# A change to a kernel

A Trainium2 kernel in raw Bass. Each change is traced through the code before it is run; then its result is given, and at the end why.

## The inputs

From the reference program:

~~~python
D_MODEL = 1024
BATCH = 1
SEQ = 128
DEPTH = 2
DEC_BATCH = 1
DEC_SEQ = 512
PAST_LEN = 128
GRID_W = 64
HY_W = 256
HY_ORDER = 2
N_BANDS = 8
POS_EMB = 1 + 2 * N_BANDS
FILT_HID = 64
N_HEADS = 8
Q_LORA = 256
KV_LORA = 128
NOPE_DIM = 64
ROPE_DIM = 32
V_DIM = 64
ROPE_BASE = 10000.0
Q_BLOCK = 128
FN_GROUPS = 4
FN_GROUP_W = 64
FN_W = FN_GROUPS * FN_GROUP_W
N_BRANCH = 3
D_FF = 2816
EPS = 1e-6
IN_COLS = 3 * HY_W + Q_LORA + KV_LORA + ROPE_DIM + FN_W + N_BRANCH * D_MODEL
kernel_name = 'hybrid_hyena_mla_fnet_diffusion_step'
_drawn_inputs = setup_inputs
def setup_inputs(seed: int = 0) -> dict:
    key = jax.random.key(seed)
    ks = jax.random.split(key, 32)
    f32 = jnp.float32
    def nrm(k, shape, scale=1.0):
        return jax.random.normal(k, shape, f32) * scale
    D = D_MODEL
    return {
        'x_prompt': nrm(ks[0], (BATCH, SEQ, D)),
        'x_sample': nrm(ks[1], (DEC_BATCH, DEC_SEQ, D)),
        'cache_ckv': nrm(ks[2], (DEC_BATCH, DEPTH, PAST_LEN, KV_LORA)),
        'cache_krope': nrm(ks[3], (DEC_BATCH, DEPTH, PAST_LEN, ROPE_DIM)),
        'c': nrm(ks[4], (DEC_BATCH, D)),
        'c_ctx': nrm(ks[5], (D,)),
        'w_ada': nrm(ks[6], (DEPTH, D, 9 * D), 0.5 * D ** -0.5),
        'b_ada': nrm(ks[7], (DEPTH, 9 * D), 0.01),
        'norm_g': 1.0 + nrm(ks[8], (DEPTH, 3, D), 0.05),
        'w_ffn_up': nrm(ks[9], (DEPTH, 2, D, 2 * D_FF), D ** -0.5),
        'w_ffn_down': nrm(ks[10], (DEPTH, 2, D_FF, D), D_FF ** -0.5),
        'w_in': nrm(ks[11], (DEPTH, D, IN_COLS), D ** -0.5),
        'hy_conv_w': nrm(ks[12], (DEPTH, 3, 3 * HY_W), 3 ** -0.5),
        'hy_conv_b': nrm(ks[13], (DEPTH, 3 * HY_W), 0.01),
        'hy_filt_w1': nrm(ks[14], (DEPTH, POS_EMB, FILT_HID), POS_EMB ** -0.5),
        'hy_filt_b1': nrm(ks[15], (DEPTH, FILT_HID), 0.1),
        'hy_filt_w2': nrm(ks[16], (DEPTH, FILT_HID, FILT_HID), FILT_HID ** -0.5),
        'hy_filt_b2': nrm(ks[17], (DEPTH, FILT_HID), 0.1),
        'hy_filt_w3': nrm(ks[18], (DEPTH, FILT_HID, 2 * HY_ORDER * HY_W), FILT_HID ** -0.5),
        'hy_skip': nrm(ks[19], (DEPTH, HY_ORDER, HY_W), 0.5),
        'w_hy_out': nrm(ks[20], (DEPTH, HY_W, D), HY_W ** -0.5),
        'q_norm_g': 1.0 + nrm(ks[21], (DEPTH, Q_LORA), 0.05),
        'w_qb': nrm(ks[22], (DEPTH, Q_LORA, N_HEADS * (NOPE_DIM + ROPE_DIM)), Q_LORA ** -0.5),
        'kv_norm_g': 1.0 + nrm(ks[23], (DEPTH, KV_LORA), 0.05),
        'w_kvb': nrm(ks[24], (DEPTH, KV_LORA, N_HEADS * (NOPE_DIM + V_DIM)), KV_LORA ** -0.5),
        'w_mla_o': nrm(ks[25], (DEPTH, N_HEADS * V_DIM, D), (N_HEADS * V_DIM) ** -0.5),
        'w_fnet': nrm(ks[26], (DEPTH, FN_W, D), FN_W ** -0.5),
        'w_out': nrm(ks[27], (DEPTH, D, D), D ** -0.5),
        'final_g': 1.0 + nrm(ks[28], (D,), 0.05),
    }
def setup_inputs(seed=0):
    import zlib
    import numpy as np
    out = dict(_drawn_inputs(seed))
    spreads = {}
    factors = {'cache_ckv': 8.0,
     'cache_krope': 8.0,
     'b_ada': 3.813,
     'hy_conv_b': 23.735,
     'hy_filt_b1': 6.957,
     'hy_filt_b2': 5.897,
     'q_norm_g': 8.0}
    for name, (base, spread) in spreads.items():
        noise = np.random.default_rng([zlib.crc32(name.encode()), seed]).standard_normal(out[name].shape)
        drawn = base * np.exp(spread * noise) if base else spread * noise
        out[name] = __import__('jax').numpy.asarray(drawn.astype(out[name].dtype))
    for name, factor in factors.items():
        out[name] = (out[name] * factor).astype(out[name].dtype)
    return out
~~~

## The kernel

This version passes the check below. Parts that the changes do not touch are left out, as marked.

~~~python
import math
from contextlib import ExitStack
from itertools import accumulate
import numpy as np
import concourse.bass as bass
import concourse.mybir as mybir
F32 = mybir.dt.float32
F32R = mybir.dt.float32r
ALU = mybir.AluOpType
ACT = mybir.ActivationFunctionType
AX = mybir.AxisListType
P = 128
D = 1024
KT = D // P
# ... lines 15 to 22 left out
HEADS = 8
NOPE, ROPE, VD = 64, 32, 64
# ... lines 25 to 58 left out
LAYER_KINDS = FFN_KINDS + ["mix"] * 6 + ["kept"] * 10 + (["heads"] + ["gate"] * 3) * 4 + ["proj"] * 4 + ["out"] * 4 + FFN_KINDS
# ... lines 60 to 65 left out
TABLE_OF = {KINDS.index("kept", LAYER_AT[l]) + i: t for l in range(DEPTH) for i, t in enumerate(TABLE_ORDER)}
PREPARE_OF = dict(zip([p for p, kind in enumerate(KINDS) if kind == "prepare"], PREPARED.values()))
PROJ_AT = [KINDS.index("proj", LAYER_AT[l]) for l in range(DEPTH)]
ROUNDED = list(accumulate(kind != "kept" for kind in KINDS))
# ... lines 70 to 76 stand in the diff
ADA_STEP = with_tables(ADA_LAYER, 0) + ADA_LAYER
def walk(n, first=False, last=False):
    steps = [(i, j) for i in range(n) for j in range(2)]
    if first:
# ... lines 81 to 84 left out
def turn_of(n, first=False):
    return [(i, 1 if first and i in (1, 2) else 0) for i in range(n)]
def head_order():
# ... lines 88 to 103 left out
    done, first, fills, out, busy = {}, {}, 0, [], []
    for at, (what, n) in enumerate(order):
        if what == "F":
            panel = fills // 8 // 3 * 4 + 1 + fills // 8 % 3
            first.setdefault(panel, at)
            done[panel] = at
            fills += 1
        elif what == "Q" and n % 2 == 0:
            first[n // 2 * 4] = at
        elif what == "V":
            done[n * 4] = at
        elif what == "P":
            busy.append((order.index(("T", 5 * n + 3)), at))
    rounds, splits, last = {}, {}, 0
    for panel in range(2, 18):
        last = max(last, done.get(panel - 3, -2) + ROUND_LAG)
# ... lines 120 to 122 left out
        assert last + 3 < first.get(panel, len(order) + 9)
        rounds.setdefault(min(last, len(order) - 1), []).append(panel)
# ... lines 125 to 128 left out
        assert split < first.get(panel, len(order) + 9)
        splits.setdefault(min(split, len(order) - 1), []).append(panel)
    fills = 0
    for at, (what, n) in enumerate(order):
        out.append((what, fills if what == "F" else n))
        fills += what == "F"
        out += [("R", panel) for panel in rounds.get(at, [])] + [("L", panel) for panel in splits.get(at, [])]
    assert fills == 2 * 2 * 24
    return out
# ... lines 138 to 148 stand in the diff
FILTERS += [step for f in range(5) for step in (("forward", 0, f), ("channels", f))] + [("low_sums",)]
TURNS = [("turn", 0), ("channels", 0), ("channels", 1), ("forward", 0, 0), ("channels", 2), ("forward", 0, 1)]
# ... lines 151 to 157 left out
    def __call__(self, sem, k=1):
# ... lines 159 to 162 left out
def program(nc, x, w_ada, w_up, w_down, w_mix, w_qkv, w_gate, w_proj, w_out, tables, small, cst_in, cvec, feats, par,
            w_first, c_cols, y_out, ckv_out, krope_out):
    ctx = ExitStack()
    with ctx:
        def sem(name):
            return ctx.enter_context(nc.semaphore(name))
        base = (nc.sbuf_base + 63) // 64 * 64
        def place(at, *specs):
            out = []
            for name, shape, dt in specs:
                out.append(nc.alloc_sbuf_tensor_at(name, shape, dt, offset=at))
                at += 4 * int(np.prod(shape[1:]))
                at = (at + 31) // 32 * 32
            return out, at
        (h, raw, whi), at = place(base, ("h", [P, KT, T], F32), ("raw", [P, SLOTS, PANEL], F32), ("whi", [P, SLOTS, PANEL], F32R))
        (wlo,), _ = place(base + 4 * KT * T, ("wlo", [P, SLOTS, PANEL], F32R))
        SM0 = at
        (smh, sml, cs_t, pr, ada, gm), at = place(
# ... lines 181 to 189 left out
        N0 = at
        (nh, nl), at = place(N0, ("n_hi", [P, KT, T], F32R), ("n_lo", [P, KT, T], F32R))
        W0 = at
# ... lines 193 to 199 stand in the diff
        (fqp,), _ = place(X0 + 4 * (16 * P + 20 * HYW + NSM), ("freq_pairs", [P, 2, 2, 2 * HYW], F32))
        (mz0, mz20, mk0, mr0), _ = place(
            W0, ("start_sin_h", [P, T], F32), ("start_sin_z", [P, T], F32), ("start_sin_k", [P, T], F32), ("start_sin_r", [P, T], F32))
        ada_rows = pieces[0:2, 0, :]
        (asd0, fqo), _ = place(W0, ("start_taps_abs", [P, 2, 2 * HYW], F32), ("freq_out", [P, 2, 2 * HYW], F32))
        (hid20, ab0), _ = place(base + 4 * KT * T + 4 * (2 * SLOTS - 1) * PANEL,
                                ("start_filter_hidden", [P, T], F32), ("start_abs_taps0", [P, 5, HYW], F32))
        (ft0,), _ = place(base + 4 * KT * T + 4 * (2 * SLOTS - 1) * PANEL + 4 * T, ("start_features", [P, T], F32))
        (qa, kvr, krr), A0 = place(W0, ("q_low", [P, 2, T], F32), ("kv_low", [P, T], F32), ("k_rope_h2", [P, T], F32))
        (qnh, qnl), _ = place(W0, ("qn_hi", [P, 2, T], F32R), ("qn_lo", [P, 2, T], F32R))
# ... lines 210 to 213 left out
        (hid2,), _ = place(H0, ("filter_hidden", [P, T], F32))
# ... lines 215 to 218 left out
        (fnh,), _ = place(X0, ("fnet_in_hi", [P, 2, T], F32R))
        (fah, fal), _ = place(N0, ("fnet_mid_hi", [P, 5, 512], F32R), ("fnet_mid_lo", [P, 5, 512], F32R))
        (fnl,), _ = place(XL, ("fnet_in_lo", [P, 2, T], F32R))
        (mz, mz2), _ = place(X0 + 6 * XT, ("sin_h", [P, T], F32), ("sin_z", [P, T], F32))
        (mk, mr), _ = place(XL + 6 * XT, ("sin_k", [P, T], F32), ("sin_r", [P, T], F32))
        (ab,), _ = place(X0 + 6 * XT, ("abs_taps", [P, 5, HYW], F32))
        (sd,), _ = place(XL + 6 * XT, ("taps", [P, 2, 2 * HYW], F32))
        (asd,), _ = place(X0 + 2 * XT, ("taps_abs", [P, 2, 2 * HYW], F32))
        (fh0, fl0), _ = place(base, ("filter0_hi", [P, 5, 2 * HYW], F32R), ("filter0_lo", [P, 5, 2 * HYW], F32R))
        (fh1, fl1, fq0, fq1), _ = place(
            N0, ("filter1_hi", [P, 5, 2 * HYW], F32R), ("filter1_lo", [P, 5, 2 * HYW], F32R),
            ("filter0_freq", [P, 5, 2 * HYW], F32), ("filter1_freq", [P, 5, 2 * HYW], F32))
        fhs, fls, fqs = (fh0, fh1), (fl0, fl1), (fq0, fq1)
        (uh, ul, art), _ = place(base, ("u_hi", [P, 5, HYW], F32R), ("u_lo", [P, 5, HYW], F32R), ("att_scaled", [P, 3, T], F32))
        (yh,), _ = place(X0 + 2 * XT, ("spec_hi", [P, 10, HYW], F32R))
        (yl,), _ = place(XL + 2 * XT, ("spec_lo", [P, 10, HYW], F32R))
        (asq_q,), _ = place(X0 + 6 * XT, ("att_sq_q", [P, 2, T], F32))
        (asq_kv,), _ = place(XL + 6 * XT, ("att_sq_kv", [P, T], F32))
        (krt0,), _ = place(XL, ("k_rope_tmp", [P, TL], F32))
        (pth, ptl), _ = place(base, ("probs_t_hi", [P, 5, TL], F32R), ("probs_t_lo", [P, 5, TL], F32R))
        (vh, vl, krt), _ = place(SM0, ("v_hi", [P, KEYS], F32R), ("v_lo", [P, KEYS], F32R), ("q_rope_tmp", [P, TL], F32))
# ... lines 240 to 242 left out
        (qh,), _ = place(X0 + 6 * XT, ("q_hi", [P, 2, T], F32R))
        (ql,), _ = place(XL + 6 * XT, ("q_lo", [P, 2, T], F32R))
        gate_out, _ = place(CS0, ("gate_out0", [P, T], F32), ("gate_out1", [P, T], F32))
        (pch, pcl), _ = place(PR0 + 4000, ("ctx_probs_hi", [P, TC], F32R), ("ctx_probs_lo", [P, TC], F32R))
        khs, kls = (kh, kh1), (kl, kl1)
        assert max(end1, end2, end3, end4) <= nc.sbuf_usable_end
        (gb, yc, prod), _ = place(W0, ("gates", [P, 3, 3, T], F32), ("mixed", [P, 2, T], F32), ("branch", [P, T], F32))
        tps = ctx.enter_context(nc.psum_tensor("tile_psum", [P, 2, 2, 512], F32))
        mps = ctx.enter_context(nc.psum_tensor("misc_psum", [P, 2, 2, 512], F32))
# ... lines 252 to 264 left out
        ccs = lrs
        junk = tn[:, :, :].rearrange("p a t -> p (a t)")[:, 0:D]
        def probs(n):
            return prm("w3", 0, T) if n % 3 == 2 else pm[:, n % 3, :]
        def smat(ap, at, n=P):
# ... lines 270 to 276 stand in the diff
        tile_done = [sem(f"tile_done{s}") for s in range(2)]
        tile_free = [sem(f"tile_free{s}") for s in range(2)]
        misc_done = [sem(f"misc_done{s}") for s in range(2)]
        misc_free = [sem(f"misc_free{s}") for s in range(2)]
        dve_own = sem("dve_own")
# ... lines 282 to 291 left out
        back = [sem(f"n_back{half}") for half in range(2)]
# ... lines 293 to 331 left out
            def tile(self):
                s, self.tiles = self.tiles % 2, self.tiles + 1
                return Slot(s, tile_done[s], tile_free[s], self.due)
# ... lines 335 to 339 left out
        def _(pe):
# ... lines 341 to 358 left out
            def panel():
# ... lines 360 to 370 left out
            def tile():
                return taken(slots.tile()).s
# ... lines 373 to 384 left out
            def gemm(p, b0, hi, lo, k0, n, each=None, low=False):
# ... lines 386 to 397 left out
                ins.then_inc(t.done, 1)
# ... lines 399 to 412 left out
            def pair(i, j, n, hi, lo, each=None, mid=None):
# ... lines 414 to 431 left out
                ins.then_inc(t.done, 1)
# ... lines 433 to 440 left out
            def spread(j):
# ... lines 442 to 446 left out
                ins.then_inc(m.done, 1)
# ... lines 448 to 457 left out
            def end(steps, n, hi, lo):
                for i, j in steps[-6:]:
                    early = (i, j) == (1, 1)
# ... lines 461 to 492 left out
            def mlp(n, features, hidden):
                if n == 0:
                    pe.wait_ge(feat_in, due(feat_in, 16))
                    pe.wait_ge(par_in, due(par_in, 16))
                    filter_mlp(prm("w1"), features, 17)
                else:
                    pe.wait_ge(sin_out, due(sin_out))
                    filter_mlp(prm("w2"), hidden, FHID, P)
                    due(sin_out)
            def raw_taps(o, t, hidden):
                if (o, t) == (0, 0):
                    pe.wait_ge(hid_on, due(hid_on))
                m = misc()
                pe.matmul(mps[:, m, 0, :], hidden[:, t * P:(t + 1) * P], prm("w3", o * 512, (o + 1) * 512), start=True, stop=True)\
                    .then_inc(misc_done[m], 1)
            def l1_norms(ab):
                pe.wait_ge(abs_ready, due(abs_ready, 5))
                m = misc()
                for c in range(2):
                    for g, ts in enumerate((range(4), range(4, 5))):
                        at_ = 2 * (2 * c + g)
                        for t in ts:
                            ins = pe.matmul(mps[:, m, 0, at_:at_ + 2], ab[:, t, c * P:(c + 1) * P], ones[:, 0:2],
                                            start=t == ts[0], stop=t == ts[-1])
                ins.then_inc(misc_done[m], 1)
            def first_filter(o, f):
# ... lines 519 to 524 left out
                for odd in range(2 if f < 4 else 1):
                    for part, sm in enumerate((SM_C, SM_S)):
# ... lines 527 to 530 left out
                                ins = pe.matmul(out, tb0[:, part, t, f * P:(f + 1) * P], sd0[:, o, t, a:a + HYW],
                                                start=t == 2 * odd, stop=t == 2 * odd + 1)
                        else:
# ... lines 534 to 553 stand in the diff
            def first_sums():
                token_sums(0)
# ... lines 556 to 562 stand in the diff
            spread(0)
            spread(1)
            for l in range(DEPTH):
                ffn(l == 0)
                begin(walk(6, first=True), from_norm(), False, KT, nh, nl)
                def taps(o, t):
                    raw_taps(o, t, hid2)
                def norms(o):
                    l1_norms(ab)
                for i in range(3, 6):
                    p = panel_hi()
                    gemm(p, 0, nh, nl, 0, KT, None, True)
                    if l and i < 5:
                        mlp(i - 3, ft, mz)
                    elif l:
                        taps(0, 2)
                        taps(0, 3)
                    gemm(p, KT, nh, nl, 0, KT)
                    if l and i == 4:
                        taps(0, 0)
                        taps(0, 1)
                if l:
                    taps(0, 4)
# ... lines 586 to 606 left out
                def to_channels_lo(p, part, ts, w_of):
                    panel_lo(p)
                    for c in range(2):
# ... lines 610 to 612 left out
                        if part == 1:
                            ins.then_inc(ts[c].done, 1)
# ... lines 615 to 618 left out
                def channels(t):
# ... lines 620 to 624 left out
                    ins.then_inc(m.done, 1)
# ... lines 626 to 641 left out
                def to_freq(o, f, m, ps, hi, lo, cols):
# ... lines 643 to 656 left out
                    ins.then_inc(m.done, 1)
                def filter_(o, f):
# ... lines 659 to 675 left out
                    ins.then_inc(m.done, 1)
                def combine(o, f):
# ... lines 678 to 696 left out
                def low_sums():
# ... lines 698 to 704 left out
                    ins.then_inc(m.done, 1)
# ... lines 706 to 723 left out
                keys, vals, turned = [None] * HEADS, None, None
# ... lines 725 to 742 left out
                for what, n in HEAD_ORDER:
                    h_, qt = n // 5, n % 5
                    s = panel0 + n // 2 * 4
                    if what == "Q":
# ... lines 747 to 753 left out
                        ins.then_inc(t.done, 1)
                    elif what == "K":
                        keys[n] = m = taken(slots.misc())
                        ks = [slice(0, KEYS // 2), slice(KEYS // 2, KEYS)]
                        mm3([mps[:, m.s, j, 0:KEYS // 2] for j in range(2)], blk(s, 4 + n % 2),
                            [(ckh[:, j], ckl[:, j]) for j in ks], True, True).then_inc(m.done, 1)
                    elif what == "V":
# ... lines 761 to 766 left out
                        ins.then_inc(m.done, 1)
# ... lines 768 to 781 left out
                    elif what == "T":
                        turned = t = taken(slots.head_tile())
# ... lines 784 to 786 left out
                        ins.then_inc(t.done, 1)
                    elif what == "P":
# ... lines 789 to 795 left out
                        mm3([tps[:, t.s, 1, 0:TC]], (vh[:, TL:T], vl[:, TL:T]), [(pch[:, :], pcl[:, :])], True, True)\
                            .then_inc(t.done, 1)
# ... lines 798 to 817 left out
        def _(sp):
            due = Due()
            at, tiles_in = [0], [0]
            def ada_load(n):
                for _ in range(n):
                    t = tiles_in[0]
                    if t == DEPTH * ADA_TILES:
                        return
                    tiles_in[0] += 1
                    if t < ADA_DOTS:
                        if t >= 4:
                            sp.wait_ge(ada_used, t - 3)
                        sp.dma_start(early[:, t % 4, :], w_ada[t]).then_inc(early_in[t % 4], 16)
                    elif t < ADA_EARLY:
                        pass
                    else:
                        sp.wait_ge(ada_used, t - 1)
                        sp.dma_start(adaw[:, t % 2, :], w_ada[t]).then_inc(ada_in[t % 2], 16)
            def load(src):
# ... lines 837 to 839 left out
                if p >= SLOTS and KINDS[p - SLOTS] == "prepare":
                    sp.wait_ge(table_kept[PREPARE_OF[p - SLOTS]], 32)
                elif p >= SLOTS:
                    sp.wait_ge(*freed[p - SLOTS])
                if KINDS[p] == "kept":
                    sp.wait_ge(table_kept[TABLE_OF[p]], 32)
                    sp.dma_start(whi[:, s, :].bitcast(F32), t_keep[TABLE_OF[p], 0]).then_inc(loaded[s], 16)
                    sp.dma_start(wlo[:, s, :].bitcast(F32), t_keep[TABLE_OF[p], 1]).then_inc(low_loaded[s], 16)
                else:
                    sp.dma_start(raw[:, s, 0:cols], src).then_inc(loaded[s], 16)
                if p == 1:
                    ada_load(ADA_EARLY - 4)
                if p >= 2:
                    ada_load(ADA_STEP[p - 2])
                if KINDS[p + 1:p + 2] == ["prepare"]:
                    load(tables[PREPARE_OF[p + 1]])
            def ffn(l, f):
                at_up = (l * 2 + f) * HT
                for c, n in enumerate(CHUNKS):
                    for i in range(n):
                        load(w_up[at_up + i])
                        if f == 1 and c == 0 and i == 0:
                            sp.wait_ge(c_kept, 16)
                            sp.wait_ge(y_done, KT * (l + 1))
                            sp.dma_start(cb[:, :, :], c_keep).then_inc(c_back, 16)
                    at_up += n
                    wd = w_down[0] if n == 8 else w_down[1]
# ... lines 867 to 877 stand in the diff
                    load(w_mix[l * 6 + i])
                for t in TABLE_ORDER:
# ... lines 880 to 889 left out
            for j in range(2):
                for k in range(KT):
                    sp.wait_ge(y_ready, j * KT + k + 1)
                    sp.dma_start(y_out[:, k, j * TH:(j + 1) * TH], h[:, k, j * TH:(j + 1) * TH]).then_inc(stored, 16)
            sp.wait_ge(stored, 2 * 16 * KT + DEPTH * 16)
            sp.wait_ge(krope_stored, DEPTH * 16)
# ... lines 896 to 938 left out
        def _(act):
# ... lines 940 to 942 left out
            def round_panel():
                p = at[0]
                at[0] += 1
                if p < len(KINDS) and KINDS[p] != "kept":
                    r, cols = p % SLOTS, WIDTH.get(KINDS[p], PANEL)
                    act.wait_ge(loaded[r], 16 * (p // SLOTS + 1))
                    act.activation(whi[:, r, 0:cols], raw[:, r, 0:cols], ACT.Copy).then_inc(hi_ready, 1)
# ... lines 950 to 955 left out
            def seen(slot):
                act.wait_ge(slot.done, slot.done_at)
                return slot
            def tile():
                return seen(slots.tile())
# ... lines 961 to 968 left out
            def root(out, width, m, ready):
                act.activation(halves(out), mps[:, m.s, :, 0:TH], ACT.Sqrt, bias=eps, scale=1.0 / width).then_inc(ready, 1)
            hi_made = [0]
            def token_root(j):
# ... lines 973 to 975 left out
                act.activation(rs[:, 3 * j:3 * j + 3], mps[:, m, 0, 0:6:2], ACT.Sqrt, bias=eps, scale=1.0 / D).then_inc(rms_out, 1)
# ... lines 977 to 1018 left out
            def ffn(norm, last):
                for c, n in enumerate(CHUNKS):
                    for i, j in walk(n, first=c == 0):
# ... lines 1022 to 1025 left out
                        act.activation(xh[:, i, tok], hf[:, i % 2, tok], ACT.Copy).then_inc(hid_hi, 1)
                        if (i, j) in turn_of(n, first=c == 0):
                            round_panel()
# ... lines 1029 to 1037 left out
            def split_hi(out, src, ready=op_hi):
                act.activation(out, src, ACT.Copy).then_inc(ready, 1)
# ... lines 1040 to 1044 left out
            def first_taps(o, t):
                slots.misc()
                act.wait_ge(taps_ready, due(taps_ready))
                act.activation(asd0[:, (5 * o + t) % 2, :], sd0[:, o, t, :], ACT.Abs).then_inc(abs_on, 1)
# ... lines 1049 to 1057 stand in the diff
                    if o:
                        act.wait_ge(fq_kept[f], 32)
                    act.activation(fqp[:, f, 1, :], tps[:, m.s, 1, :], ACT.Copy).then_inc(odd_out, 1)
                    first_slots[o, f] = m
                    return
                act.activation(fqo[:, o, :], tps[:, m.s, 0, :], ACT.Copy).then_inc(m.free, 1)
# ... lines 1064 to 1079 stand in the diff
                else:
                    act.wait_ge(x_in, due(x_in, 16))
                square(m)
            W3 = PAR["w3"][0]
            act.dma_start(ft0[0:17, :], feats[0:17, :]).then_inc(feat_in, 16)
            act.dma_start(ccs[:, :], c_cols).then_inc(cols_in, 16)
# ... lines 1086 to 1094 left out
            act.activation(ccs[:, :], ccs[:, :], ACT.Silu).then_inc(cols_on, 1)
# ... lines 1096 to 1098 left out
            act.dma_start(c_keep, cb[:, :, :]).then_inc(c_kept, 16)
            sin(0, hid20, mz0, mr0)
# ... lines 1101 to 1113 stand in the diff
            for b in range(4):
                act.wait_ge(fq_kept[b], 64 if b < 2 else 16)
            for l in range(DEPTH):
# ... lines 1117 to 1121 left out
                def hyena_in(j):
                    t = tile()
                    for c in range(2):
                        for bank, c0, c1, t0, t1, g in SEGMENTS[1:] if j else SEGMENTS[:1]:
                            ins = act.activation(upad[:, c, t0 + 1 + 2 * g:t1 + 1 + 2 * g], tps[:, t.s, c, c0:c1], ACT.Copy)
                            ins.then_inc(t.free if c and g == j else conv_in, 1)
                def q_in(j):
                    t = tile()
                    for c in range(2):
                        ins = act.activation(qa[:, c, j * TH:(j + 1) * TH], tps[:, t.s, c, 0:TH], ACT.Copy)
                    ins.then_inc(t.free, 1)
                norm_slot = []
                def taps(o, t):
# ... lines 1135 to 1138 left out
                def norms(o):
# ... lines 1140 to 1184 left out
                act.activation(halves(kvr[:, :]), tile2(t), ACT.Copy).then_inc(t.free, 1)
# ... lines 1186 to 1192 left out
                act.activation(halves(krr[FHID:P, :]), tps[FHID:P, t.s, :, 0:TH], ACT.Copy).then_inc(t.free, 1)
# ... lines 1194 to 1202 left out
                def filter_(o, f):
                    m = tile()
                    if f == 4:
                        act.activation(fqs[o][:, f, :], tps[:, m.s, 0, :], ACT.Copy).then_inc(m.free, 1)
                    else:
                        act.activation(fqs[o][:, f + 2, :], tps[:, m.s, 1, :], ACT.Copy).then_inc(odd_out, 1)
                def combine(o, f):
# ... lines 1210 to 1287 left out
                def gate_job(q):
# ... lines 1289 to 1291 left out
                    act.activation(gate_out[q // 2 % 2][:, q % 2 * TH:(q % 2 + 1) * TH], tps[:, 1, q % 2, 0:TH], ACT.Copy).then_inc(fill_free, 1)
                for what, n in HEAD_ORDER:
                    h_, qt = n // 5, n % 5
                    if what == "Q":
# ... lines 1296 to 1298 left out
                        act.activation(qf[R, TL:T], tps[R, t.s, 1, TL - TH:TH], ACT.Copy).then_inc(q_copy, 1)
# ... lines 1300 to 1324 left out
                    elif what == "P":
                        t = seen(slots.head_tile())
                        rows = slice((n % 2) * VD, (n % 2 + 1) * VD)
# ... lines 1328 to 1351 left out
        def _(dve):
            due = Due()
            slots = Slots(due)
            at, tiles_done, made = [0], [0], [0]
# ... lines 1356 to 1372 left out
            def seen(slot):
                dve.wait_ge(slot.done, slot.done_at)
                return slot
            def tile():
                return seen(slots.tile())
# ... lines 1378 to 1385 left out
            def add_square():
                dve.wait_ge(sq_out, due(sq_out))
                dve.tensor_tensor(acc[:, :], acc[:, :], sq[:, :], ALU.add).then_inc(sq_used, 1)
                dve.wait_ge(sq_used, due(sq_used))
# ... lines 1390 to 1396 left out
            def normalise(layer, i, j, m, ks):
# ... lines 1398 to 1411 left out
                for k in ks:
                    if k != ks[-1]:
                        coming.append(scale(k + 1))
                    t, made = coming.pop(0)
                    dve.wait_ge(t_ready, made)
# ... lines 1417 to 1431 left out
            def ada_tiles(n):
                for _ in range(n):
                    t = tiles_done[0]
                    if t == DEPTH * ADA_TILES:
                        return
                    tiles_done[0] += 1
                    if t < ADA_EARLY:
                        w, arrived = early[:, t % 4, :], early_in[t % 4]
# ... lines 1440 to 1442 left out
                    if t:
                        dve.wait_ge(ada_half, t if t < ADA_EARLY else t - (ADA_EARLY - ADA_DOTS))
                    dve.scalar_tensor_tensor(out=junk, in0=w, scalar=1.0, in1=cb[:, 0, :], op0=ALU.mult, op1=ALU.mult,
                                             accum_out=ada[:, t, 0:1]).then_inc(ada_half, 1)
                    dve.scalar_tensor_tensor(out=w, in0=w, scalar=1.0, in1=cb[:, 1, :], op0=ALU.mult, op1=ALU.mult,
                                             accum_out=ada[:, t, 1:2]).then_inc(ada_used, 1)
            def section(layer, j):
                sec = slice(layer * ADA_TILES + 8 * j, layer * ADA_TILES + 8 * j + 8)
                b_ada = cst("b_ada")[:, sec].unsqueeze(2).broadcast_to([P, 8, 2])
                dve.wait_ge(ada_used, sec.stop)
                own(dve.tensor_tensor(ada[:, sec, :], ada[:, sec, :], b_ada, ALU.add))
                if j % 3 == 1:
                    i = 8 * (j // 3)
                    ng = cst("norm_g")[:, layer * 24 + i:layer * 24 + i + 8].unsqueeze(2).broadcast_to([P, 8, 2])
                    own(dve.scalar_tensor_tensor(out=gm[:, i:i + 8, :], in0=ada[:, sec, :], scalar=1.0, in1=ng,
                                                 op0=ALU.add, op1=ALU.mult))
                elif j in (2, 8):
                    own(dve.tensor_scalar(ada[:, sec, :], ada[:, sec, :], 0.5, None, ALU.mult))
            def ada_step(n):
                for _ in range(n):
                    ada_tiles(1)
# ... lines 1464 to 1471 stand in the diff
                dve.wait_ge(sq_out, due(sq_out, 2))
                if i == 0:
# ... lines 1474 to 1481 left out
            def update(section, i, j):
                t = tile()
                for m in range(2):
                    for a, b, g in HALVES[j]:
                        hs = h[:, 2 * i + m, a:b]
                        ins = dve.scalar_tensor_tensor(out=hs, in0=tps[:, t.s, m, a - j * TH:b - j * TH],
                                                       scalar=ada[:, l * ADA_TILES + 8 * section + 2 * i + m, g:g + 1],
# ... lines 1489 to 1491 left out
            def into_h(section, plan):
                for i, j in walk(4):
                    update(section, i, j)
                    if j == 0:
                        split_panel()
                        ada_step(plan[i])
                    catch_up(j)
            def into_h_last(section, plan, layer, norm):
# ... lines 1500 to 1513 left out
                m0 = open_norm(0)
# ... lines 1515 to 1530 left out
            def ffn(f, norm, m1, last):
                plan = ADA_PLAN[f]
                for c, n in enumerate(CHUNKS):
# ... lines 1534 to 1550 left out
                    if c == 2:
                        m1 = into_h_last(2 if f == 0 else 8, plan[n:], *last)
# ... lines 1553 to 1559 left out
            def mlp(n, z, k_, r):
                m, bias = misc(), prm(("b1", "b2")[n])
                magic, c1 = 1.5 * 2 ** 23, 6.28125
                F = slice(0, P if n else FHID)
                dve.tensor_scalar(halves(z[F, :]), mps[F, m.s, :, 0:TH], bias[F, :], None, ALU.add).then_inc(m.free, 1)
                dve.wait_ge(m.free, m.free_at)
                own(dve.tensor_scalar(k_[F, :], z[F, :], 1 / (2 * math.pi), magic, ALU.mult, ALU.add))
                own(dve.tensor_scalar(k_[F, :], k_[F, :], magic, None, ALU.subtract))
                own(dve.scalar_tensor_tensor(out=r[F, :], in0=k_[F, :], scalar=-c1, in1=z[F, :], op0=ALU.mult, op1=ALU.add))
                own(dve.scalar_tensor_tensor(out=r[F, :], in0=k_[F, :], scalar=-(2 * math.pi - c1), in1=r[F, :],
                                             op0=ALU.mult, op1=ALU.add))
                dve.tensor_scalar(r[F, :], r[F, :], 3.1415925, -3.1415925, ALU.min, ALU.max).then_inc(sin_in, 1)
# ... lines 1572 to 1581 left out
            def made_taps(out, t, m):
                dve.tensor_tensor(out.rearrange("p (a c) -> p a c", a=2), mps[:, m.s, 0, :].rearrange("p (a c) -> p a c", a=2),
# ... lines 1584 to 1590 left out
            def first_taps(o, t):
                made_taps(sd0[:, o, t, :], t, misc())
                for i in ([t - 1] if t else []) + ([t] if t == 4 else []):
                    both = asd0[:, (5 * o + i) % 2, :]
                    dve.wait_ge(abs_on, due(abs_on))
# ... lines 1596 to 1603 stand in the diff
                dve.tensor_scalar(iv, mps[:, m.s, 0, 0:8:2], EPS, None, ALU.add).then_inc(m.free, 1)
                dve.wait_ge(m.free, m.free_at)
# ... lines 1606 to 1610 left out
            mlp(0, mz20, mk0, mr0)
            dve.wait_ge(w3_in, 16)
            turn_signs()
            dve.wait_ge(silu_out, due(silu_out))
# ... lines 1615 to 1625 stand in the diff
            def first_filter(o, f):
                first_slots[o, f] = slots.tile()
            def both_halves(m, low, high):
                dve.wait_ge(odd_out, due(odd_out))
                own(dve.tensor_tensor(low, tps[:, m.s, 0, :], high, ALU.add))
# ... lines 1631 to 1640 stand in the diff
            opened = []
            def first_sums():
# ... lines 1643 to 1649 stand in the diff
            normalise(0, 0, 0, m0, range(KT))
            split_panel()
            for l in range(DEPTH):
                m1 = ffn(0, (l, 0), m1, (l, 1))
# ... lines 1654 to 1664 left out
                normalise(l, 1, 1, m1, range(4))
                t10 = slots.tile()
                normalise(l, 1, 1, m1, range(4, KT))
# ... lines 1668 to 1719 left out
                def taps(o, t):
# ... lines 1721 to 1731 left out
                def combine(o, f):
# ... lines 1733 to 1805 left out
                def low_spread():
                    for rows, k0, g in (((kvr[:, :],), 2, "kv_g"), ((qa[:, 0, :], qa[:, 1, :]), 0, "q_g")):
                        m = misc()
                        for i, src in enumerate(rows):
                            dve.scalar_tensor_tensor(out=art[:, k0 + i, :], in0=src, scalar=prm(g, i, i + 1),
                                                     in1=flat(mps, m.s)[:, 0:T], op0=ALU.mult, op1=ALU.mult).then_inc(low_ready, 1)
# ... lines 1812 to 1841 left out
                for what, n in HEAD_ORDER:
# ... lines 1843 to 1887 left out
                    elif what == "P":
                        t = seen(slots.head_tile())
                        rows = slice((n % 2) * VD, (n % 2 + 1) * VD)
# ... lines 1891 to 1910 left out
                m1 = into_h_last(5, [0] * 4, l, 2)
                m1 = ffn(1, (l, 2), m1, (l + 1, 0))
            finish(1, m1)
def transform_tables():
# ... lines 1915 to 1920 left out
    def panel(m):
# ... lines 1922 to 1963 left out
def blocks(w):
    k, m = w.shape
    return w.reshape(k // P, P, m // P, P).transpose(0, 2, 1, 3)
def as_panel(bs):
    return np.concatenate(bs, axis=1)
def feature_major(a):
    return np.ascontiguousarray(a.T.reshape(-1, P, a.shape[0]).transpose(1, 0, 2))
# ... lines 1971 to 1977 stand in the diff
    down, at = [], 0
    for n in CHUNKS:
        d = inp["w_ffn_down"][:, :, at * P:(at + n) * P].reshape(DEPTH, 2, n, P, 4, 2, P)
        down.append(d.transpose(0, 1, 4, 3, 5, 2, 6).reshape(DEPTH, 2, 4, P, 2 * n * P))
        at += n
    w_down8 = np.stack(down[:2], axis=2).reshape(DEPTH * 2 * 8, P, PANEL)
    w_down6 = down[2].reshape(DEPTH * 2 * 4, P, 2 * 6 * P)
    w_mix, w_qkv, w_gate, w_proj, w_out, par = [], [], [], [], [], []
    for l in range(DEPTH):
        w = inp["w_in"][l]
        zero = np.zeros((D, NOPE), f)
# ... lines 1989 to 1992 left out
        qb, kvb = inp["w_qb"][l].reshape(2, P, HEADS, QK), inp["w_kvb"][l].reshape(P, HEADS, NOPE + VD)
# ... lines 1994 to 2000 left out
        ys = [blocks(inp[n][l]) for n in ("w_hy_out", "w_mla_o", "w_fnet")]
# ... lines 2002 to 2006 left out
        wo = blocks(inp["w_out"][l])
# ... lines 2008 to 2055 left out
~~~

## The check

Each version is built for the chip and then run in the instruction-level simulator with its race detector on. The run must end, and the outputs must be finite and agree with the reference within bounds. A version can fail by a data race, a semaphore race, a deadlock, NaN or inf, wrong values, a read of memory that it has not written, or a refusal by the build. The simulator fills memory that was never written with NaN and refuses most reads of bytes that still belong to an earlier tile.

## Change 1, to the kernel above

~~~diff
--- before.py
+++ after.py
@@ -70,7 +70,7 @@
 LOW_ARRIVED = [16 * sum(KINDS[q] == "kept" for q in range(p % SLOTS, p + 1, SLOTS)) for p in range(len(KINDS))]
 WIDTH = {"heads": 7 * P, "down6": 12 * P}
 ADA_EARLY = 16
-ADA_DOTS = 12
+ADA_DOTS = 8
 ADA_PLAN = [[0, 0, 2, 2, 1, 1, 1, 1] + [1] * 4 + [2] * 8 + [2, 2, 1, 1] + [2] * 6 + [1, 1, 0, 0],
             [0, 0, 2, 2, 1, 1, 1, 1] + [0] * 4 + [1] * 8 + [0] * 4 + [1] * 6 + [1, 1, 0, 0]]
 ADA_LAYER = ADA_PLAN[0] + [0] * (len(LAYER_KINDS) - 2 * len(FFN_KINDS)) + ADA_PLAN[1]
@@ -138,11 +138,12 @@
 ROUND_LAG = 5
 HEAD_ORDER = head_order()
 PROJECTIONS = [(1, 2, 4), (2, 6, 2), (0, 0, 2)]
-FIRST_ORDER = [("taps", 0, t) for t in range(5)] + [("taps", 1, 0), ("turned",), ("taps", 1, 1)]
-FIRST_ORDER += [("filter", 0, 0), ("taps", 1, 2), ("filter", 0, 1), ("combine", 0, 0), ("taps", 1, 3), ("filter", 0, 4)]
-FIRST_ORDER += [("combine", 0, 1), ("taps", 1, 4), ("filter", 1, 0), ("norms", 0), ("norms", 1), ("add_squares", 0, 2), ("ada",)]
-FIRST_ORDER += [("combine", 1, 0), ("add_squares", 2, 4), ("filter", 1, 1), ("ada",), ("add_squares", 4, 6), ("combine", 1, 1), ("ada",)]
-FIRST_ORDER += [("add_squares", 6, 8), ("sums",), ("filter", 1, 4)]
+FIRST_ORDER = [("taps", 0, 0), ("rows", 1), ("taps", 0, 1), ("ada",), ("taps", 0, 2), ("rows", 2), ("taps", 0, 3), ("ada",), ("taps", 0, 4)]
+FIRST_ORDER += [("rows", 3), ("taps", 1, 0), ("rows_out",), ("taps", 1, 1), ("filter", 0, 0), ("turned",), ("taps", 1, 2), ("ada",)]
+FIRST_ORDER += [("filter", 0, 1), ("combine", 0, 0), ("taps", 1, 3), ("filter", 0, 4), ("combine", 0, 1), ("taps", 1, 4), ("kept", 0, 0)]
+FIRST_ORDER += [("filter", 1, 0), ("kept", 0, 1), ("add_square", 0), ("ada",), ("add_square", 1), ("norms", 0), ("norms", 1), ("combine", 1, 0)]
+FIRST_ORDER += [("filter", 1, 1), ("add_square", 2), ("ada",), ("add_square", 3), ("kept", 1, 0), ("combine", 1, 1), ("add_square", 4), ("panel",)]
+FIRST_ORDER += [("add_square", 5), ("ada",), ("add_square", 6), ("add_square", 7), ("sums",), ("kept", 1, 1), ("filter", 1, 4)]
 FILTERS = [("filter", 0, 0), ("norms", 0), ("taps", 1, 0), ("taps", 1, 1), ("combine", 0, 0), ("filter", 0, 1), ("taps", 1, 2)]
 FILTERS += [("taps", 1, 3), ("combine", 0, 1), ("filter", 0, 4), ("taps", 1, 4), ("turn", 0), ("filter", 1, 0), ("norms", 1), ("squares",)]
 FILTERS += [("combine", 1, 0), ("filter", 1, 1), ("combine", 1, 1), ("filter", 1, 4)]
@@ -193,7 +194,7 @@
         (sg, hf, acc, sq, tn, cb, adaw), end1 = place(
             W0, ("gate_act", [P, 2, T], F32), ("hidden", [P, 2, T], F32), ("sq_sum", [P, T], F32),
             ("squares", [P, T], F32), ("scaled", [P, 2, T], F32), ("c_rows", [P, 2, D], F32), ("w_ada", [P, 2, D], F32))
-        (early, pieces), _ = place(N0, ("w_ada_early", [P, 4, D], F32), ("w_ada_rows", [P, KT, 4 * P], F32))
+        (early, pieces), _ = place(N0, ("w_ada_early", [P, 4, D], F32), ("w_ada_rows", [P, 4, 8 * P], F32))
         (ab1,), _ = place(N0 + 4 * 8 * D, ("start_abs_taps1", [P, 5, HYW], F32))
         (tb0, sd0, smraw), _ = place(
             X0, ("start_tables", [P, 2, 4, 2 * P], F32), ("start_taps", [P, 2, 5, 2 * HYW], F32), ("small_raw", [P, NSM], F32))
@@ -270,7 +271,8 @@
             return ap[:, at:at + n]
         loaded, low_loaded = [sem(f"panel_loaded{s}") for s in range(SLOTS)], [sem(f"panel_low_loaded{s}") for s in range(SLOTS)]
         hi_ready, lo_ready = sem("panel_hi_ready"), sem("panel_lo_ready")
-        early_in, piece_in = [sem(f"ada_early_in{k}") for k in range(4)], [sem(f"ada_rows_in{k}") for k in range(2)]
+        early_in, piece_in = [sem(f"ada_early_in{k}") for k in range(4)], [sem(f"ada_rows_in{k}") for k in range(4)]
+        rows_used = sem("ada_rows_used")
         cols_in, cols_on, turned_out, w3_in = sem("c_cols_in"), sem("c_cols_silu"), sem("ada_turned"), sem("w3_in")
         ada_in, ada_used = [sem(f"ada_in{k}") for k in range(2)], sem("ada_used")
         ada_half = sem("ada_half_done")
@@ -534,20 +536,24 @@
                             ins = pe.matmul(out, smraw[:, sm:sm + P], sd0[:, o, 4, a:a + HYW], start=True, stop=True)
                 ins.then_inc(m.done, 1)
             mlp(0, ft0, mz0)
+            mlp(1, ft0, mz0)
             rows = taken(slots.tile())
             pe.wait_ge(cols_on, 1)
-            def row_products(half):
-                pe.wait_ge(piece_in[half], 16)
-                for k in range(4 * half, 4 * half + 4):
-                    ins = pe.matmul(tps[0:2, rows.s, 0, :], ccs[:, 2 * k:2 * k + 2], pieces[:, k, :], start=k == 0, stop=k == KT - 1)
-                return ins
+            def row_products(i):
+                pe.wait_ge(piece_in[i], 16)
+                for k in (2 * i, 2 * i + 1):
+                    for bank in range(2):
+                        ins = pe.matmul(tps[0:2, rows.s, bank, :], ccs[:, 2 * k:2 * k + 2], pieces[:, k % 4, bank * 512:(bank + 1) * 512],
+                                        start=k == 0, stop=k == KT - 1)
+                if i == 3:
+                    ins.then_inc(rows.done, 1)
+                else:
+                    ins.then_inc(rows_used, 1)
             row_products(0)
-            mlp(1, ft0, mz0)
-            row_products(1).then_inc(rows.done, 1)
             def turn_rows():
                 pe.wait_ge(rows.free, rows.free_at)
                 m = misc()
-                for i in range(4):
+                for i in range(8):
                     ins = pe.matmul(mps[:, m, 0, 2 * i:2 * i + 2], ada_rows[:, i * P:(i + 1) * P], ident[0:2, 0:2], start=True, stop=True)
                 ins.then_inc(misc_done[m], 1)
             pe.wait_ge(consts_in, due(consts_in, 16))
@@ -556,7 +562,8 @@
                 token_sums(1)
             def nothing(*which):
                 pass
-            first = {"combine": nothing, "add_squares": nothing, "ada": nothing, "taps": lambda o, t: raw_taps(o, t, hid20), "norms": lambda o: l1_norms((ab0, ab1)[o]),
+            first = {"combine": nothing, "add_square": nothing, "ada": nothing, "kept": nothing, "rows_out": nothing, "panel": nothing,
+                     "rows": row_products, "taps": lambda o, t: raw_taps(o, t, hid20), "norms": lambda o: l1_norms((ab0, ab1)[o]),
                      "filter": first_filter, "sums": first_sums, "turned": turn_rows}
             for what, *which in FIRST_ORDER:
                 first[what](*which)
@@ -867,11 +874,14 @@
                     row = (l * 2 + f) * 8 + 4 * c if n == 8 else (l * 2 + f) * 4
                     for i in range(4):
                         load(wd[row + i])
-            for half in range(2):
-                sp.dma_start(pieces[:, 4 * half:4 * half + 4, :], w_first[4 * half:4 * half + 4].rearrange("k p c -> p k c"))\
-                    .then_inc(piece_in[half], 16)
-                ada_load(1)
-            ada_load(2)
+            for i in range(4):
+                if i > 1:
+                    sp.wait_ge(rows_used, i - 1)
+                sp.dma_start(pieces[:, 2 * i % 4:2 * i % 4 + 2, :], w_first[2 * i:2 * i + 2].rearrange("k p c -> p k c"))\
+                    .then_inc(piece_in[i], 16)
+                if i < 2:
+                    ada_load(1 + i)
+            ada_load(1)
             for l in range(DEPTH):
                 ffn(l, 0)
                 for i in range(6):
@@ -1049,9 +1059,6 @@
                 if (o, t) == (1, 0):
                     act.wait_ge(small_in, due(small_in, 16))
                     split_hi(smh[:, :], smraw[:, :], small_hi)
-                elif (o, t) == (1, 4):
-                    round_panel()
-                    round_panel()
             def first_filter(o, f):
                 m = tile()
                 if f < 4:
@@ -1064,16 +1071,18 @@
                 act.wait_ge(m.free, m.free_at)
                 act.dma_start(fq_keep[o, f], fqo[:, o, :]).then_inc(fq_kept[2 + o], 16)
             first_slots = {}
-            def first_combine(o, f):
+            def first_kept(o, f):
                 m = first_slots[o, f]
                 act.wait_ge(m.free, m.free_at)
                 for half in range(2):
                     act.dma_start(fq_keep[o, f + 2 * half], fqp[:, f, half, :]).then_inc(fq_kept[f], 16)
-            def add_squares(m0, m1):
-                for m in range(m0, m1):
-                    next_square(m)
-                if m1 == KT:
+            def one_square(m):
+                next_square(m)
+                if m == KT - 1:
                     due(sq_used)
+            def first_panel():
+                round_panel()
+                round_panel()
             def next_square(m):
                 if m:
                     act.wait_ge(sq_used, due(sq_used))
@@ -1101,13 +1110,15 @@
             sin(1, hid20, mz0, mr0)
             def first_turned():
                 slots.misc()
-            t = tile()
-            act.activation(ada_rows[:, :], tps[0:2, t.s, 0, :], ACT.Copy).then_inc(t.free, 1)
+            def rows_out():
+                t = tile()
+                act.activation(ada_rows.rearrange("p (b c) -> p b c", b=2), tps[0:2, t.s, :, :], ACT.Copy).then_inc(t.free, 1)
             def first_sums():
                 token_root(0)
                 token_root(1)
             first = {"taps": first_taps, "norms": lambda o: slots.misc(), "filter": first_filter, "sums": first_sums,
-                     "turned": first_turned, "combine": first_combine, "add_squares": add_squares, "ada": lambda: None}
+                     "turned": first_turned, "combine": lambda o, f: None, "kept": first_kept, "add_square": one_square, "ada": lambda: None,
+                     "rows": lambda i: None, "rows_out": rows_out, "panel": first_panel}
             for what, *which in FIRST_ORDER:
                 first[what](*which)
             norm_hi(0, 0, 0, range(KT))
@@ -1464,8 +1475,8 @@
                     if tiles_done[0] == ADA_DOTS:
                         tiles_done[0] = ADA_EARLY
                         dve.sem_inc(ada_used, ADA_EARLY - ADA_DOTS)
-                    if tiles_done[0] % 8 == 0 and tiles_done[0] > made[0]:
-                        made[0] = tiles_done[0]
+                    while made[0] + 8 <= tiles_done[0]:
+                        made[0] += 8
                         section((made[0] - 1) // ADA_TILES, (made[0] - 1) % ADA_TILES // 8)
             def sum_squares(i, j):
                 tok = slice(j * TH, (j + 1) * TH)
@@ -1596,8 +1607,6 @@
                     dve.tensor_tensor((ab0, ab1)[o][:, i, :], both[:, 0:HYW], both[:, HYW:], ALU.max).then_inc(abs_ready, 1)
                 if (o, t) == (1, 0):
                     small_lo()
-                elif o or t % 2:
-                    ada_step(1)
             def norms(o):
                 m = misc()
                 iv = inv[:, 4 * o:4 * o + 4]
@@ -1615,11 +1624,10 @@
             ada_step(1)
             mlp(1, mz20, mk0, mr0)
             filter_hidden(hid20)
-            ada_step(1)
             slots.tile()
             def first_turned():
                 m = misc()
-                dve.tensor_copy(ada[:, ADA_DOTS:ADA_EARLY, :].rearrange("p t g -> p (t g)"), mps[:, m.s, 0, 0:8]).then_inc(m.free, 1)
+                dve.tensor_copy(ada[:, ADA_DOTS:ADA_EARLY, :].rearrange("p t g -> p (t g)"), mps[:, m.s, 0, 0:2 * (ADA_EARLY - ADA_DOTS)]).then_inc(m.free, 1)
                 dve.wait_ge(m.free, m.free_at)
             dve.wait_ge(consts_in, due(consts_in, 16))
             first_slots = {}
@@ -1631,10 +1639,9 @@
                 dve.tensor_tensor(high, tps[:, m.s, 0, :], high, ALU.subtract).then_inc(m.free, 1)
             def first_combine(o, f):
                 both_halves(first_slots[o, f], fqp[:, f, 0, :], fqp[:, f, 1, :])
-            def add_squares(m0, m1):
-                for m in range(m0, m1):
-                    add_square()
-                if m1 == KT:
+            def one_square(m):
+                add_square()
+                if m == KT - 1:
                     dve.sem_inc(sum_ready, 1)
                     dve.sem_inc(sum_ready, 1)
                     split_panel()
@@ -1643,7 +1650,8 @@
                 opened.extend([open_norm(0), open_norm(1)])
                 ada_step(1)
             first = {"taps": first_taps, "norms": norms, "filter": first_filter, "sums": first_sums, "turned": first_turned,
-                     "combine": first_combine, "add_squares": add_squares, "ada": lambda: ada_step(1)}
+                     "combine": first_combine, "kept": lambda o, f: None, "add_square": one_square, "ada": lambda: ada_step(1),
+                     "rows": lambda i: None, "rows_out": lambda: None, "panel": lambda: None}
             for what, *which in FIRST_ORDER:
                 first[what](*which)
             m0, m1 = opened
@@ -1971,7 +1979,7 @@
 def lay_out(inp):
     f = np.float32
     swap = np.concatenate([np.arange(8, 16), np.arange(8), np.arange(24, 32), np.arange(16, 24)])
-    w_first = inp["w_ada"][0][:, ADA_DOTS * P:ADA_EARLY * P].reshape(KT, P, 4 * P)
+    w_first = inp["w_ada"][0][:, ADA_DOTS * P:ADA_EARLY * P].reshape(KT, P, 8 * P)
     w_ada = inp["w_ada"].reshape(DEPTH, D, ADA_TILES, P).transpose(0, 2, 3, 1).reshape(DEPTH * ADA_TILES, P, D)
     up = inp["w_ffn_up"].reshape(DEPTH, 2, KT, P, 2, HT, P)
     w_up = up.transpose(0, 1, 5, 3, 4, 2, 6).reshape(DEPTH * 2 * HT, P, PANEL)
~~~

### Trace

1. Hunks in order.
- `ADA_DOTS` 12 to 8. It feeds `ada_load`, `ada_tiles`, `ada_step`, `first_turned` and `lay_out`.
- `FIRST_ORDER`: new kinds `rows`, `rows_out`, `kept`, `add_square`, `panel`.
- `pieces` is `[P, 4, 8*P]`.
- `piece_in` has four semaphores; `rows_used` is new.
- PE: four `row_products`, two banks of one tile slot, eight small transposing matmuls.
- SP: four piece loads into two half-buffers.
- ACT: `round_panel` leaves `first_taps`; `first_kept`, `one_square`, `first_panel` and `rows_out` appear.
- DVE: `while` replaces `if` around `section`; `ada_step` calls move; `first_turned` copies 16 columns.
- Host: `w_first` is reshaped to `(KT, P, 8*P)`.

2. Space of `pieces`. Old 8 x 512 x 4 = 16384 bytes, new 4 x 1024 x 4 = 16384. `early` is also 16384, so `pieces` still ends at `N0 + 32768`, where `ab1` starts (`4 * 8 * D`). `ada_rows = pieces[0:2, 0, :]` grows to [2, 1024]. The host slice 8*128 to 16*128 has 1024 columns, so (8, 128, 1024) fits. The DRAM declaration is left out.

3. Are the halves of `pieces` overwritten while PE reads? `2 * i % 4` gives 0, 2, 0, 2. For i=2 SP waits `rows_used` 1, set by the last matmul of `row_products(0)`, which read k=0,1 in slots 0,1. For i=3 it waits 2, set by `row_products(1)` on slots 2,3. PE reads `k % 4`: 4,5 to 0,1 and 6,7 to 2,3, after its own `piece_in[i]` reaches 16. The Trainium skill's TensorE page states that matmuls complete in program order, so one increment on the last is sound. Closed.

4. PSUM of the rows. Output is `tps[0:2, rows.s, bank, :]`, 512 fp32, one bank each. `start=k == 0` opens each bank once and k=7 ends it. Interleaved taps go to `mps`, other banks, so the accumulation bits are safe. The stationary operand has 2 columns, the moving one 512, both legal. `rows.done` rises once, at i=3. ACT copies [2, 2, 512] through `rearrange(... b=2)` and adds one `t.free`. It overwrites slot 0 of `pieces` only after all four products. Closed.

5. Do the engines agree on slots? Tiles: rows 0 (slot 0), f00 1 (slot 1), f01 slot 0, f04 slot 1, f10 slot 0, f11 slot 1, f14 slot 0. ACT takes rows in `rows_out`, before `("filter", 0, 0)`; DVE takes it by `slots.tile()` before the list. Misc slots are taken by both `mlp` calls, then taps, `turned`, norms and `sums` in one shared list. Moving `mlp(1)` before `rows` changes only the relative order of two separate counters. Closed.

6. Can the start deadlock? SP issues pieces 0, ada tile 0, pieces 1, tiles 1 and 2, then waits for `rows_used` 1. `row_products(0)` follows `mlp(1)` on PE, which needs the ACT sine. `cols_on` is raised by ACT before `sin(0, ...)`. List dots 1 and 2 use loaded tiles. Tile 3 is used at the third list `ada`, after `taps 1 2`; its load needs `rows_used` 2, that is `("rows", 1)`, second in the list. Tile 7 waits `ada_used` 4, met by tile 3. PE's `turn_rows` waits `rows.free`, given by `rows_out` earlier on ACT. No cycle is visible.

7. Count of dots. Old: two outside the list, six in taps, three `ada`, one in sums, 12. New: one outside, `ada` entries 2+1+0+1+1+1 = 6, one in sums: 8, equal to `ADA_DOTS`. The later wait `t - (ADA_EARLY - ADA_DOTS)` is 8 for tile 16, equal to the eight `ada_half` increments. SP's wait for tile 16 is 15, reached by 8 + 8.

8. `first_turned` writes `ada[:, 8:16, :]`, 16 values, from `mps[:, m.s, 0, 0:16]`. PE writes columns 2i to 2i+1 for i=0 to 7. All are written. `turned` precedes `sums`, so section 1 has its data.

9. Sections. At the eighth step `tiles_done` becomes 8, then 16, with `dve.sem_inc(ada_used, 8)`. The `while` runs section (0,0) and (0,1). Can section 0's wait on 8 pass at 7 + 8 = 15 while tile 7's dot still writes `ada[:, 7, 1]`? The skill's PSUM page says sequencer-only increments do not signal completion of engine instructions. Nothing printed between the dot and `sem_inc` waits for the dot. Formerly section 0 waited for 8 with only dot increments, and section 1 for 16, which needed all 12. So a new dependence arises, if `sem_inc` is lowered to a sequencer-only instruction; its lowering is not printed.

10. Does printed code bear on step 9? As a sum, SP's wait for 15 was formerly reachable as 11 + 4 under that early order, and as 12 + 4 in program order. That version passed, although that wait protected no data. If the increments of one engine count in order, `ada_used` runs 7, 8, 16 and the wait on 8 belongs to tile 7. The risk remains open but is not certain. The later section wait, 16, needs every increment.

11. `kept`. `fqp[:, f]` is rewritten by `first_filter(1, f)` after `act.wait_ge(fq_kept[f], 32)`. `kept 0 0` precedes `filter 1 0`, and `kept 0 1` precedes `filter 1 1`. Each waits `m.free`, raised by DVE's last combining operation. `kept 0 0` waits slot 1 at 2, f01's waits slot 0 at 3, `kept 1 0` slot 0 at 4, `kept 1 1` slot 1 at 4; the matching combines come earlier in the list. `odd_out` rises 00, 01, 10, 11, the order of the combines. Closed.

12. Squares and panels. Eight `add_square` entries, 0 to 7, appear on both engines; both do their final bookkeeping at m = 7. `panel` rounds panels 0 and 1 once, before DVE's `split_panel` at m=7, and SP has loaded both without a wait on later work. `whi` slots 0 and 1 lie away from `hid20` and `ab0`, placed at the last `whi` slot. `sq` starts at W0 + 12800, past `fqo`'s end at W0 + 8192. Closed.

13. Removed `ada_step` calls in `first_taps`: do they take away ordering for `asd0`? Calls (0,0), (0,2) and (0,4) had none before, and `abs_on` and `taps_ready` still order ACT and DVE. Some guard lines are left out.

14. Weighing. Counts, slots, banks and buffers agree. The riskiest new access is section 0's read of tile 7 after the early `sem_inc`, covered only by `dve.wait_ge(ada_used, sec.stop)` if one engine's increments land in order. Should that fail, a race would appear first. The forecast is a pass, with that reservation.

Verdict before the run: it passes the check (chance of passing: 62 in 100).

### Result

The version failed with a data race.

~~~text
RaceCondition: Single-core race (core 0)
READ(ada_t_57) without proper synchronization with prior op WRITE(ada_t_57) which is DVE instruction #77, but this READ is only synchronized with DVE instructions through #73.
Prior Instruction I-26551 : DVE TensorScalarPtr wait:S[ada_half_done]>=7 out=[dt.float32@scaled_73_set:[[1280, 128], [1, 1024]], dt.float32@ada_t_57_set+14:[[288, 128], [1, 1]]] in=[dt.float32@w_ada_early_76_set+3072:[[4096, 128], [1, 1024]], 1, dt.float32@c_rows_74_set:[[2048, 128], [1, 1024]]] op0=AluOpType.mult reverse0=False op1=AluOpType.mult reverse1=False apply_transpose=False is_tensor_scalar_addr=False is_scalar_tensor_tensor=True is_tensor_tensor_scan=False negate_second_output=False  update:S[ada_half_done]++1
Current Instruction I-26555 : DVE TensorTensor wait:S[ada_used]>=8 out=[dt.float32@ada_t_57_set:[[288, 128], [1, 16]]] in=[dt.float32@ada_t_57_set:[[288, 128], [1, 16]], dt.float32@constants_55_set+2057:[[2249, 128], [1, 8], [0, 2]]] op=AluOpType.add  update:S[dve_own]++1
~~~

## Trying a fix

Step 9 found it. I-26551 is tile 7's first dot, writing `ada_t_57` at +14; I-26555 is section 0's add. Its `S[ada_used]>=8` can be met by `sem_inc` of 8 before tile 7's own increment. The addition must follow all eight dot increments.

~~~diff
--- before.py
+++ after.py
@@ -1475,4 +1475,5 @@
                     if tiles_done[0] == ADA_DOTS:
                         tiles_done[0] = ADA_EARLY
+                        dve.wait_ge(ada_used, ADA_DOTS)
                         dve.sem_inc(ada_used, ADA_EARLY - ADA_DOTS)
                     while made[0] + 8 <= tiles_done[0]:
~~~

With the wait, the count is 8 from dots alone before 8 is added, so section 0's wait can no longer stand on the addition. The second dot of tile 7 follows its first on the same engine, so both columns are covered. Nothing else is needed to reach 8, so no deadlock arises, and totals stay 8 and 16. The remaining risk is a second race hidden by this one in the reordered start. Chance of passing: 86 in 100.

The patched version passed the check.

The run confirms that ordering the addition of 8 behind the eight dots closes the reported race, and that no second fault of the start stops the check; the patched version was not run on a chip. The patch cures the fault. It keeps all of the change, and section 0's own wait for 8 follows directly. Running section 0 before the bulk `sem_inc` would give the same order through section 0's own wait; that form was not run.

## Why change 1 failed

The rule that decides is on the PSUM page of the Trainium skill: a sequencer-only instruction, semaphore operations among them, waits only for the dispatch of earlier engine work. So a `sem_inc` does not show that the dot issued just before it has completed. Only earlier work that some wait or an explicit drain in front of it covered is known to be done. Before the change section 0 ran when `tiles_done` reached 8, while the bulk increment came only after 12 dots, so its wait for 8 could count dots alone. In the patched version the bulk amount comes after the increments that this wait counts, so it is harmless there. The VectorE page reports stale same-engine reads on trn2 between consecutive instructions with no semaphore between, and says that one intervening instruction removes them. Tile 7's second dot stands between its first dot and section 0's addition, so on a chip the value of the second dot, `ada[:, 7, 1]`, is the likelier one to be read stale. That is inferred; the failing version was not run on a chip.

The trace in hindsight. Step 9 found the exact fault. Step 10 talked it down: "If the increments of one engine count in order, `ada_used` runs 7, 8, 16". That order was assumed against the page step 9 had just cited, and step 14 rested the pass on it.

Step 10 also used SP's wait for 15 as evidence, though by its own words that wait "protected no data", so the earlier pass tests nothing here. The sound comparison was in step 9 itself: formerly only dot increments came before section 0's wait. Section 1's wait for 16 needs every increment before and after the change, so only section 0's wait lost its meaning.

Step 7 calls SP's wait of 15 for tile 16 "reached by 8 + 8". In the patched version 8 + 8 is right. Tile 16 goes to `adaw`, not to `early`, so even an early pass of that wait would have threatened no shown dot.

To carry over. When a bulk `sem_inc` shares a counter with completion increments and its size or place changes, recompute for every later wait on that counter whether the bulk amount can stand in for a write the wait must cover.
